# A change to a kernel

A Trainium2 kernel in raw Bass. Each change is traced through the code before it is run; then its result is given, and at the end why.

## The inputs

From the reference program:

~~~python
D_MODEL = 1024
BATCH = 1
SEQ = 512
DEPTH = 2
DEC_BATCH = 8
DEC_SEQ = 1
PAST_LEN = 2048
PAGE_SIZE = 128
N_MIXERS = 2
N_NSA_LAYERS = (DEPTH + 1) // 2
N_GLA_LAYERS = DEPTH // 2
NSA_HEADS = 16
NSA_HEAD_DIM = D_MODEL // NSA_HEADS
NSA_KV_HEADS = 4
NSA_GROUP = NSA_HEADS // NSA_KV_HEADS
NSA_Q_COLS = NSA_HEADS * NSA_HEAD_DIM
NSA_KV_COLS = 2 * NSA_KV_HEADS * NSA_HEAD_DIM
NSA_GATE_OFF = NSA_Q_COLS + 3 * NSA_KV_COLS
NSA_PROJ = NSA_GATE_OFF + 3 * NSA_HEADS
CMP_BLK = 64
SEL_BLK = 64
N_SEL = 16
WINDOW = 512
WIN_Q_BLK = 128
SEL_Q_BLK = 32
ATTN_SCALE = NSA_HEAD_DIM ** -0.5
ROPE_THETA = 10000.0
NEG_INF = -1e30
SEL_FORCE = 1e4
GLA_HEADS = 4
GLA_DK = D_MODEL // 2
GLA_DV = D_MODEL
GLA_DK_HEAD = GLA_DK // GLA_HEADS
GLA_DV_HEAD = GLA_DV // GLA_HEADS
GLA_RANK = 16
GLA_TAU = 16.0
GLA_CHUNK = 32
GLA_SCALE = GLA_DK_HEAD ** -0.5
GLA_PROJ = 2 * GLA_DK + 2 * GLA_DV + GLA_RANK
D_FF = -(-8 * D_MODEL // (3 * 256)) * 256
DN_ALPHA = (2.0 * DEPTH) ** 0.25
~~~

The reference program's inputs, by name, type and shape:

~~~text
x_prompt: float32 [1, 512, 1024]
x_sample: float32 [8, 1, 1024]
cache_cmp_kv: float32 [1, 160, 128, 2, 4, 64]
cache_slc_kv: float32 [1, 160, 128, 2, 4, 64]
cache_win_kv: float32 [1, 8, 512, 2, 4, 64]
state_gla: float32 [1, 8, 4, 128, 256]
page_table: int32 [8, 16]
nsa_w_in: float32 [1, 1024, 2608]
nsa_b_gate: float32 [1, 48]
nsa_pe_cmp: float32 [1, 64, 2, 64]
nsa_w_cmp1: float32 [1, 64, 2, 64, 64]
nsa_w_cmp2: float32 [1, 2, 64, 64]
nsa_w_out: float32 [1, 1024, 1024]
gla_w_in: float32 [1, 1024, 3088]
gla_w_gate2: float32 [1, 16, 512]
gla_b_gate2: float32 [1, 512]
gla_norm_g: float32 [1, 1024]
gla_w_out: float32 [1, 1024, 1024]
ffn_w_gu: float32 [2, 1024, 5632]
ffn_w_down: float32 [2, 2816, 1024]
ln_g: float32 [2, 2, 1024]
ln_b: float32 [2, 2, 1024]
~~~

## The kernel

This version passes the check below. Parts that the changes do not touch are left out, as marked.

~~~python
from collections import namedtuple
from contextlib import ExitStack
import numpy as np
import concourse.bass as bass
from concourse import mybir
ALU = mybir.AluOpType
ACT = mybir.ActivationFunctionType
AX = mybir.AxisListType
F32 = mybir.dt.float32
F32R = mybir.dt.float32r
I32 = mybir.dt.int32
BF16 = mybir.dt.bfloat16
U32 = mybir.dt.uint32
P = 128
D_MODEL = 1024
KT = D_MODEL // P
SEQ = 512
TILES = SEQ // P
NB = 8
NTOK = SEQ + NB
HALF = NTOK // 2
ROWS = [P] * TILES + [NB]
# ... lines 23 to 54 left out
        self.eng, self.sem, self.n = eng, sem, 0
# ... lines 56 to 76 left out
def phase_project(nc, io, ps, xT, X, S, cst):
# ... lines 78 to 85 left out
    NU = QT + 4 * len(BR)
    ROPED = list(range(QT)) + [QT, QT + 1, QT + 4, QT + 5]
    NATURAL = {QT + 6: 0, QT + 10: 1}
    with ExitStack() as ctx:
        def sb(name, shape, dt=F32):
            return ctx.enter_context(nc.sbuf_tensor(name, shape, dt))
        def sem(name):
            return cst["sems"].new(name)
# ... lines 94 to 149 left out
        def _(sp):
# ... lines 151 to 153 left out
            for u in range(NU):
# ... lines 155 to 163 left out
                if u == SPREAD0 - 1:
                    sp.wait_ge(xT_done, 2 * NT)
                    sp.dma_start(S["x_saved"], xT[:].rearrange("p k t -> p (k t)")).then_inc(xT_saved, 16)
# ... lines 167 to 189 left out
        def _(pool):
# ... lines 191 to 198 left out
            def x_low(n):
# ... lines 200 to 202 left out
                nc.gpsimd.tensor_tensor(X[1][part], xT[part], X[0][part].bitcast(F32), ALU.subtract).then_inc(xl_done, 1)
# ... lines 204 to 211 left out
            for u in range(NU):
                if u + SLOTS < NU:
                    take_low(u + SLOTS)
                if u in ROPED:
# ... lines 216 to 219 left out
                    nc.gpsimd.tensor_tensor(by_cos[:, i % 2], target(u), rope[:, 0 if u < QT else 2], ALU.mult).then_inc(cos_done, 1)
# ... lines 221 to 223 left out
        def _(pe):
# ... lines 225 to 247 left out
            def turn(br):
                pe.wait_ge(raw_done, QT + 4 * (br + 1))
                if br < 2:
                    pe.wait_ge(rope_done, QT + 2 * (br + 1))
                for t in range(NT):
                    n = br * NT + t
                    if n >= 2:
                        nat_free(pe, n - 2)
                    for f in range(4):
                        src = S["kT"][:, br, f, :] if br < 2 and f < 2 else kvT[:, f, :]
                        ins = nc.tensor.transpose(ps[0:ROWS[t], 6 + n % 2, f * P:(f + 1) * P],
                                                  src[:, t * P:t * P + ROWS[t]], cst["ident"][:])
                    ins.then_inc(nat_done, 1)
# ... lines 261 to 288 left out
        def _(act):
# ... lines 290 to 298 left out
            for n in range(2 * NT):
# ... lines 300 to 304 left out
                nc.scalar.copy(X[0][part], xT[part]).then_inc(xh_done, 1)
# ... lines 306 to 332 left out
        def _(dve):
            for n in range(2 * NT):
# ... lines 335 to 337 left out
                nc.vector.tensor_copy(xT[:, hf * 4:hf * 4 + 4, t * P:t * P + ROWS[t]], src).then_inc(xT_done, 1)
# ... lines 339 to 343 left out
            def rotate(i):
# ... lines 345 to 347 left out
                nc.vector.tensor_tensor(halves(by_sin[:, i % 2]), ps[:, 4:6, 0:HALF], halves(rope[:, 1 if i < QT else 3]),
                                        ALU.mult).then_inc(sin_done, 1)
                dve.wait_ge(sin_done, i + 1)
                dve.wait_ge(cos_done, i + 1)
                nc.vector.tensor_tensor(roped(ROPED[i]), by_sin[:, i % 2], by_cos[:, i % 2], ALU.add).then_inc(rope_done, 1)
# ... lines 353 to 359 left out
            nc.vector.tensor_tensor(gpre[:, 0:TILES, :], pg[:, 0:TILES, :], bg[:].unsqueeze(1).to_broadcast([P, TILES, 48]),
                                    ALU.add).then_inc(gate_pre, 1)
            nc.vector.tensor_tensor(gpre[0:NB, TILES, :], pg[0:NB, TILES, :], bg[0:NB, :], ALU.add).then_inc(gate_pre, 1)
# ... lines 363 to 379 left out
def phase_compress(nc, io, ps, S, cst):
# ... lines 381 to 396 left out
    with ExitStack() as ctx:
        def sb(name, shape, dt=F32):
            return ctx.enter_context(nc.sbuf_tensor(name, shape, dt))
        def sem(name):
            return cst["sems"].new(name)
# ... lines 402 to 413 left out
        rows_sp, rows_act, rows_sw = ([sem("rows_%s%d" % (n, s)) for s in range(2)] for n in ("sp", "act", "sw"))
# ... lines 415 to 507 left out
        def _(dve):
# ... lines 509 to 524 left out
            def shift_scores():
                dve.wait_ge(pm_in, 16 * 2)
                dve.wait_ge(s_done, 1)
                for t in range(TILES):
                    src = ps[:, 4 + t, :].rearrange("p (h n) -> p h n", h=HEADS)[:, :, 0:NPB]
                    nc.vector.tensor_tensor(s4[:, t], src, S["pm_add"][:, t, :].unsqueeze(1).to_broadcast([P, HEADS, NPB]),
                                            ALU.add).then_inc(s_taken, 1)
# ... lines 532 to 552 left out
            def activate(n):
# ... lines 554 to 558 left out
                if p == 0:
                    nc.vector.tensor_copy(pe_bias[own, 1:2], bank[far, 0, PEC:PEC + 1]).then_inc(bias_done, 1)
                    dve.wait_ge(bias_done, 2 * c + 1)
                    nc.vector.tensor_tensor(pe_bias[own, 0:1], bank[own, 0, PEC:PEC + 1], pe_bias[own, 1:2],
                                            ALU.add).then_inc(bias_done, 1)
# ... lines 564 to 568 left out
                nc.vector.scalar_tensor_tensor(out=pre[own, :, 0:taken(n)], in0=bank[own, :, 0:taken(n)], scalar=pe_bias[own, 0:1],
                                               in1=other[own, :, 0:taken(n)], op0=ALU.add, op1=ALU.add).then_inc(pre_done, 1)
            def finish(n):
# ... lines 572 to 578 left out
                nc.vector.tensor_tensor(hid[own, :, p * COLS:(p + 1) * COLS], pre[own, :, 0:COLS],
                                        sig[own, :, 0:COLS], ALU.mult).then_inc(hid_done, 1)
# ... lines 581 to 602 left out
        def _(pe):
# ... lines 604 to 612 left out
            def prompt_values():
                pe.wait_ge(ckx_ready, 2)
                nc.tensor.transpose(ps[0:TILES * G, 7, P:2 * P], S["ckT"][:, 1, NALL - XC:NALL],
                                    cst["ident"][:]).then_inc(vp_done, 1)
# ... lines 617 to 631 left out
                        ins = nc.tensor.transpose(ps[:, 4 + t, g * P:(g + 1) * P], sT[:, g, t * P:(t + 1) * P], cst["ident"][:])
# ... lines 633 to 662 left out
def load_pages(eng, io, S, i, step, batches, arrived, free=None):
# ... lines 664 to 689 left out
def phase_cmp_attention(nc, io, ps, S, cst):
    NPB = SEQ // BLK
    COLS = NB * PAGES * G
    with ExitStack() as ctx:
        def sb(name, shape, dt=F32):
            return ctx.enter_context(nc.sbuf_tensor(name, shape, dt))
        def sem(name):
            return cst["sems"].new(name)
# ... lines 698 to 782 left out
        def _(dve):
# ... lines 784 to 791 left out
            nc.vector.tensor_scalar(nmx[:], mxs[:], -SCALE, None, ALU.mult).then_inc(s2_ready, 1)
            dve.wait_ge(e2_done, 1)
            ch.step(nc.vector.reciprocal(sms[:], sms[:]))
            nc.vector.tensor_scalar(ss[:], ss[:], sms[:], None, ALU.mult).then_inc(p2_ready, 1)
# ... lines 796 to 813 left out
def phase_attention(nc, io, ps, X, S, cst, next_units):
# ... lines 815 to 904 left out
    with ExitStack() as ctx:
        def sb(name, shape, dt=F32):
            return ctx.enter_context(nc.sbuf_tensor(name, shape, dt))
        def sem(name):
            return cst["sems"].new(name)
# ... lines 910 to 963 left out
        def _(sp):
# ... lines 965 to 967 left out
            sp.dma_start(S["xT"][:].rearrange("p k t -> p (k t)"), S["x_saved"]).then_inc(xT_back, 16)
# ... lines 969 to 986 left out
        def _(pe):
# ... lines 988 to 1005 left out
            def turn(n, f):
                pe.wait_ge(scaled, n + 1)
                b = fill(("turn", n, f))
                for x, (a, k) in enumerate(blocks(n)[f]):
                    ins = nc.tensor.transpose(ps[:, b, x * P:(x + 1) * P], e[n % EB][:, a, k * P:(k + 1) * P],
                                              cst["ident"][:])
                ins.then_inc(fill_done, 1)
# ... lines 1013 to 1042 left out
            def keys(i, f):
# ... lines 1044 to 1047 left out
                for b in range(2):
                    for m in range(SUBP):
                        ins = nc.tensor.transpose(ps[:, at, (2 * b + m) * P:(2 * b + m + 1) * P],
                                                  ring[:, i % DEPTH, 2 * hb + b, m, j * P:(j + 1) * P], cst["ident"][:])
# ... lines 1052 to 1078 left out
            def probs(q, f):
                pe.wait_ge(exp_done, 2 * (q + 1))
                at = fill(("probs", q, f))
                if f < FILLS - 1:
                    for u in range(4):
                        k = key0(4 * f + u)
                        ins = nc.tensor.transpose(ps[:, at, u * P:(u + 1) * P], sc[:, q, k:k + P], cst["ident"][:])
                else:
                    pe.wait_ge(pn_done, 2 * (q + 1))
                    for br in range(2):
                        ins = nc.tensor.transpose(ps[0:NB, at, br * P:(br + 1) * P], pn[:, q, br, :], cst["ident"][:])
                ins.then_inc(fill_done, 1)
            def values(i):
                _, q, s = STEPS[i]
                br = 0 if s < SUB_S else 1
                out = slice(br * 256, br * 256 + 256)
# ... lines 1095 to 1112 left out
            def back(q):
                pe.wait_ge(acc_ready, 2 * (q + 1))
                nc.tensor.transpose(ps[:, fill(("back", q, 0)), 0:P], acc[:, q].rearrange("p u d -> p (u d)"),
                                    cst["ident"][:]).then_inc(fill_done, 1)
# ... lines 1117 to 1122 left out
            for kind, n, f in ORDER:
# ... lines 1124 to 1126 left out
                elif kind == "turn":
                    turn(n, f)
# ... lines 1129 to 1140 left out
        def take(eng, copy, step):
# ... lines 1142 to 1144 left out
            if kind == "turn":
# ... lines 1146 to 1161 left out
        def _(act):
            def exps(n):
                act.wait_ge(nmx_ready, n + 1)
                if n >= EB:
                    act.wait_ge(fill_done, FILL["turn", n - EB, len(blocks(n - EB)) - 1] + 1)
# ... lines 1167 to 1194 left out
        def _(dve):
# ... lines 1196 to 1203 left out
            def gate(n):
# ... lines 1205 to 1208 left out
                nc.vector.reciprocal(rg[:, n % 4], psm[:, n % 4]).then_inc(recip, 1)
                dve.wait_ge(recip, n + 1)
                g = S["gates"][:, t, :].rearrange("p (b j a r) -> p b j r a", j=2, a=2, r=R)[:, 1 + br, p // R, p % R]
                nc.vector.tensor_tensor(rg[:, n % 4], rg[:, n % 4], g, ALU.mult).then_inc(rg_ready, 1)
# ... lines 1213 to 1215 left out
            def out_low(n):
                p, t, _ = UN[n]
                dve.wait_ge(o_high, n // 2 + 1)
                part = (slice(None), p, slice(t * P, (t + 1) * P))
                dve.wait_ge(o_done, n // 2 + 1)
                nc.vector.scalar_tensor_tensor(out=X[1][part], in0=o_raw[:, n // 2 % 2], scalar=1.0,
                                               in1=X[0][part].bitcast(F32), op0=ALU.mult, op1=ALU.subtract)
            def keep_scores(i):
# ... lines 1224 to 1226 left out
                if s < SUB_S:
                    m = S["selneg"][:, q, 4 * s:4 * s + 4].unsqueeze(2).to_broadcast([P, 4, BLK])
                    nc.vector.tensor_tensor(sc[:, q, s * KW:(s + 1) * KW].rearrange("h (n l) -> h n l", l=BLK),
                                            src.rearrange("h (n l) -> h n l", l=BLK), m, ALU.add).then_inc(sc_out, 1)
# ... lines 1231 to 1240 left out
            def new_probs(q):
                for br in range(2):
                    c = (NS, KEYS)[br] - 1
                    dve.wait_ge(exp_done, 2 * q + br + 1)
                    nc.vector.tensor_scalar(pn[:, q, br, :], hot[:, q, :], sc[:, q, c:c + 1], None, ALU.mult).then_inc(pn_done, 1)
            def take_out(q):
                dve.wait_ge(pv_done, SUBS * (q + 1))
                dve.wait_ge(exp_done, 2 * (q + 1))
                ch.step(nc.vector.reciprocal(sm[:, q, :], sm[:, q, :]))
                ch.step(nc.vector.tensor_tensor(gs[:, q, :], gq[:, q, 1:3], sm[:, q, :], ALU.mult))
                ch.step(nc.vector.tensor_scalar(red[:, 1], S["ocmp"][:, q], gq[:, q, 0:1], None, ALU.mult))
                for br in range(2):
                    nc.vector.tensor_tensor(og[:, br], ps[:, SAMPLE, br * 256:br * 256 + 256]
                                            .rearrange("h (g d) -> h g d", g=G),
                                            gm[:].unsqueeze(2).to_broadcast([P, G, D]), ALU.mult).then_inc(og_done, 1)
                    dve.wait_ge(og_done, 2 * q + br + 1)
                    ch.step(nc.vector.tensor_reduce(red[:, 0], og[:, br].rearrange("h g d -> h d g"), AX.X, ALU.add))
                    for u in range(1 if br == 0 else 2):
                        ins = nc.vector.scalar_tensor_tensor(out=red[:, 1] if br == 0 else acc[:, q, u], in0=red[:, 0],
                                                             scalar=gs[:, q, br:br + 1], in1=red[:, 1], op0=ALU.mult, op1=ALU.add)
# ... lines 1261 to 1264 left out
            def take_back(q):
                step = ("back", q, 0)
                dve.wait_ge(fill_done, FILL[step] + 1)
                for low in range(2):
                    for a in range(2):
                        src = ps[own(a), bank(step), 0:P].rearrange("p (b x) -> p b x", x=32)[:, :, 0:HEADS]
                        src = src.rearrange("p b (j a r) -> p a j r b", j=2, a=2)[:, a]
                        for j in range(2):
                            part = (own(a), slice(R * j, R * j + R), slice(SEQ + q * QB, SEQ + (q + 1) * QB))
# ... lines 1274 to 1283 left out
            nc.vector.tensor_copy(unit[:], cst["ident"][:]).then_inc(above_ready, 1)
            dve.wait_ge(own_done, 1)
            nc.vector.tensor_tensor(own_gates[:], ps[:, SAMPLE, 0:QUADS * 48].rearrange("p (q b h) -> p q b h", q=QUADS, b=3),
                                    hm[:].unsqueeze(1).unsqueeze(1).to_broadcast([P, QUADS, 3, HEADS]), ALU.mult)\
                .then_inc(own_masked, 1)
            dve.wait_ge(own_masked, 1)
            nc.vector.tensor_reduce(gq[:], own_gates[:], AX.X, ALU.add).then_inc(gq_ready, 1)
# ... lines 1291 to 1309 left out
                if kind == "outs":
                    take_out(n)
Unit = namedtuple("Unit", "W col k0 kc src what m first last dst")
Final = namedtuple("Final", "y gain shift sums mean var std")
FOLD = 256
SPLIT = ((0, FOLD), (FOLD, NTOK))
G_SPLIT = ((0, 256), (256, NTOK))
LAST_ROWS = tuple((t * P, t * P + n) for t, n in enumerate(ROWS))
RAW, RING, AHEAD, BEGUN, LOADED = 4, 8, 2, 4, 6
BANK0 = 2
STAT = 6
def linear_units(W, n, src, what, dst=None):
    return [Unit(W, m * P, 0, KT, src, what, m, True, True, dst) for m in range(n)]
def gate_up_units(W, h0, nh):
    return [Unit(W, (h0 + m + up * FT) * P, 0, KT, "x", ("gate", "up")[up], m, True, True, None)
            for m in range(nh) for up in range(2)]
def down_units(W, h0, nh):
    return [Unit(W, m * P, h0, nh, "h", "res", m, h0 == 0, h0 + nh == FT, None) for m in range(KT)]
class Walk:
    def __init__(self, stages, bounds, begun):
        self.units, self.passes, self.norms, self.first = [], [], [], []
        for s, (units, head, tail) in enumerate(stages):
# ... lines 1332 to 1345 left out
        self.end = {p: i for i, p in enumerate(self.passes)}
# ... lines 1347 to 1349 left out
        self.others = [i - g for i, g in enumerate(self.gates)]
# ... lines 1351 to 1354 left out
        u, hf = self.passes[i]
        return [u + RING] if hf == 1 and u + RING < len(self.units) else []
    def hidden_at(self, u, k, hf):
        stage = max(s for s, at in enumerate(self.first) if at <= u)
        return self.ups[self.end[(self.first[stage - 1] + 2 * k + 1, hf)]] + 1
    def norm_at(self, i, after):
        return [n for n, (_, _, e) in enumerate(self.norms) if min(e + after, self.n - 1) == i]
def folded_product(nc, bank, high, low, parts, k, n, at=None):
    at = k if at is None else at
    nc.tensor.matmul(bank[:, 0:2 * FOLD].rearrange("p (a n) -> p a n", a=2), high, parts[2][:, :, at, 0:FOLD],
                     start=(k == 0), stop=False)
    return nc.tensor.matmul(bank[:, FOLD:2 * FOLD], low, parts[0][:, at, 0:FOLD], start=False, stop=(k == n - 1))
# ... lines 1367 to 1376 left out
def phase_trunk(nc, io, ps, cst, name, xT, X, H, stages, bounds, store, early=0, cast=0, begun=0, moved=None, then=None):
    walk = Walk(stages, bounds, begun)
    units, passes, norms = walk.units, walk.passes, walk.norms
    NU, NPASS, NNORM = len(units), walk.n, len(norms)
    if store is not None:
        NNORM -= 2
        before_last, first_half = norms[NNORM - 1][2], norms[NNORM][2]
        norms = norms[:NNORM]
    TURN = -NU % RING if then is not None else 0
    hidden_read = max(i for i, (u, _) in enumerate(passes) if units[u].src == "h")
    src = {"x": X, "h": H}
    bank0 = BANK0 if begun else 0
    with ExitStack() as ctx:
        def sb(n, shape, dt=F32):
            return ctx.enter_context(nc.sbuf_tensor(n + "_" + name, shape, dt))
        def sem(n):
            return cst["sems"].new(n + "_" + name)
# ... lines 1394 to 1396 left out
        sq = sb("ln_sq", [P, KT, NTOK - FOLD])
        total = sb("ln_sum", [P, 2, NTOK - FOLD])
        sd = sb("ln_sd", [P, NTOK - FOLD])
        sg, h = sb("silu", [P, 4, NTOK - FOLD]), sb("h", [P, 4, NTOK - FOLD])
        whole = sb("whole", [P, 2, FOLD])
        high_done, low_done, mm_done = sem("w_high"), sem("w_low"), sem("mm")
        silu_done, out_done, hh_done, hl_done = sem("silu"), sem("out"), sem("h_high"), sem("h_low")
        dve_own, gate_sum = sem("dve_own"), sem("gate_sum")
# ... lines 1405 to 1410 stand in the diff
        def arrived(u):
            return sum(64 if paired(units[v]) else 16 for v in range(u % RAW, u + 1, RAW))
        def high(u):
            s = (u + TURN) % RING
            return cst["w_high"][:, s] if s < AHEAD else (kept if s < BEGUN else own)[:, s - AHEAD, 0]
# ... lines 1416 to 1426 left out
            return SPLIT[hf][1] - SPLIT[hf][0]
        def cols(hf):
            return slice(*SPLIT[hf])
        def norm_at(i, after):
# ... lines 1431 to 1436 stand in the diff
            return ps[:, (i + bank0) % STAT, 0:width(passes[i][1])]
        def both_parts(i):
            return ps[:, (i + bank0) % STAT, 0:2 * FOLD].rearrange("p (a n) -> p n a", a=2)
        def gates_folded(i):
            return sum(walk.kind[j] == "gate" and passes[j][1] == 0 for j in range(i + 1))
        def made(eng, i):
            if i < begun:
                eng.wait_ge(cst["pre_mm"], i + 1)
            else:
                eng.wait_ge(mm_done, i + 1 - begun)
        def gain(n):
# ... lines 1448 to 1455 left out
        def _(sp):
            if store is not None:
                for dst, table in ((store.gain, "ln_g"), (store.shift, "ln_b")):
                    sp.dma_start(dst[:], io[table][1, 1:2, :].to_broadcast([P, D_MODEL])).then_inc(y_tabs, 16)
            for u, t in enumerate(units):
# ... lines 1461 to 1465 left out
                if moved is not None and u % MOVE == 0 and u // MOVE <= len(moved[1]):
                    sp.dma_start(*moved[1][u // MOVE - 1]).then_inc(moved[0], 16)
            if then is not None:
                split(sp, NU - 1)
                for u in range(RAW):
                    load_unit(sp, raw, cst["w_in"][then[0]], u, then[1][u])
                made(sp, hidden_read)
                for dst, src in then[2]:
                    sp.dma_start(dst, src).then_inc(cst["tabs_in"], 16)
            if moved is not None:
                sp.wait_ge(moved[0], 16 * len(moved[1]))
            if store is not None:
                for t in range(len(ROWS)):
                    sp.wait_ge(y_done, t + 1)
                    o = io["y_p"][0, t * P:(t + 1) * P, :] if t < TILES else io["y_s"][:, 0, :]
                    sp.dma_start(o, store.y[t][0:ROWS[t], :]).then_inc(y_out, 16)
                sp.wait_ge(y_out, 16 * len(ROWS))
        @block.gpsimd
        def _(pool):
            def take_low(u):
                k = units[u].kc
# ... lines 1487 to 1489 left out
            for i in range(-1, NPASS):
                for n in norm_at(i, 5):
                    c = cols(norms[n][1])
                    for k in range(KT):
                        pool.wait_ge(xh_done, n * KT + k + 1)
                        nc.gpsimd.tensor_tensor(X[1][:, k, c], xT[:, k, c], X[0][:, k, c].bitcast(F32),
                                                ALU.subtract).then_inc(xl_done, 1)
                for u in walk.cast_at(i):
                    if u >= cast:
                        take_low(u)
            if then is not None:
# ... lines 1501 to 1505 left out
        def _(pe):
            def mean_of(n):
                w = width(norms[n][1])
                pe.wait_ge(sum_done, (KT - 1) * (n + 1))
                if n:
                    pe.wait_ge(centred, 2 * n)
                nc.tensor.matmul(ps[:, STAT, 0:w], cst["mean"][:], total[:, norms[n][1], 0:w], start=True,
                                 stop=True).then_inc(mean_done, 1)
            def var_of(n):
# ... lines 1515 to 1518 left out
                nc.tensor.matmul(ps[:, STAT + 1, 0:w], cst["mean"][:], sq[:, 0, 0:w], start=True,
                                 stop=True).then_inc(var_done, 1)
            def turn(t):
                if t == 0:
# ... lines 1523 to 1537 stand in the diff
                    if passes[i][1] == hf and units[passes[i][0]].src == "x":
                        fresh[i] = n
                        break
            for i, (u, hf) in enumerate(passes):
                t = units[u]
                for n, (_, _, e) in enumerate(norms):
# ... lines 1544 to 1547 left out
                if store is not None and i in (first_half + 3, first_half + 5):
                    turn((i - first_half - 3) // 2)
# ... lines 1550 to 1553 left out
                if i >= STAT:
                    j = i - STAT
                    if walk.kind[j] == "gate":
                        pe.wait_ge(silu_done, walk.gates[j + 1])
                    else:
                        pe.wait_ge(out_done, walk.others[j + 1])
                c = cols(hf)
                for k in range(t.kc):
                    at = t.k0 + k if t.src == "x" else k
                    if t.src == "h" and t.m == 0:
                        pe.wait_ge(hl_done, walk.hidden_at(u, k, hf))
# ... lines 1565 to 1567 left out
                    if hf == 0:
                        ins = folded_product(nc, ps[:, (i + bank0) % STAT], high(u)[:, k, :], low(u)[:, k, :], a, k, t.kc, at)
# ... lines 1570 to 1572 left out
                    ins = nc.tensor.matmul(psum(i), low(u)[:, k, :], a[0][:, at, c], start=False, stop=(k == t.kc - 1))
                ins.then_inc(mm_done, 1)
            for n, (_, _, e) in enumerate(norms):
                if e + 2 >= NPASS:
                    mean_of(n)
# ... lines 1578 to 1585 stand in the diff
                k = units[u].kc
                if u >= RING:
                    made(act, walk.end[(u - RING, 1)])
                act.wait_ge(w_in[u % RAW], arrived(u))
                nc.scalar.copy(high(u)[:, 0:k], raw[:, u % RAW, 0:k]).then_inc(high_done, 1)
            def silu(i):
                g, w = walk.gates[i], width(passes[i][1])
# ... lines 1593 to 1596 left out
                made(act, i)
# ... lines 1598 to 1600 left out
            def hidden_high(i):
                u, hf = passes[i]
                j = walk.ups[i]
                act.wait_ge(out_done, walk.others[i + 1])
                nc.scalar.copy(H[0][:, units[u].m, cols(hf)], h[:, j % 4, 0:width(hf)]).then_inc(hh_done, 1)
            def shift_of(n, k):
                x = xT[:, k, cols(norms[n][1])]
                act.wait_ge(scaled, n * KT + k + 1)
# ... lines 1609 to 1625 stand in the diff
                                     scale=1.0 / D_MODEL).then_inc(y_std, 1)
            for i in range(-1, NPASS):
                if i >= 0 and walk.kind[i] == "gate":
                    silu(i)
                if i >= 0 and walk.kind[i] == "up":
                    hidden_high(i)
                for n in norm_at(i, 1):
                    w, c = width(norms[n][1]), cols(norms[n][1])
                    for q in range(2):
# ... lines 1635 to 1637 left out
                        nc.scalar.activation(sq[:, 4 * q:4 * q + 4, 0:w], xT[:, 4 * q:4 * q + 4, c], ACT.Square)\
                            .then_inc(squared, 1)
                for u in walk.cast_at(i):
                    if u >= cast:
                        round_high(u)
                if store is not None and first_half + 3 <= i <= first_half + 6:
                    (turned, deviation)[(i - first_half - 3) % 2]((i - first_half - 3) // 2)
                for n in norm_at(i, 4):
# ... lines 1646 to 1649 left out
                    nc.scalar.activation(sd[:, 0:w], ps[:, STAT + 1, 0:w], ACT.Sqrt, bias=cst["eps"][:])\
                        .then_inc(std_done, 1)
                    for k in range(KT + 1):
                        if k < KT:
                            shift_of(n, k)
                        if k:
                            act.wait_ge(normed, n * KT + k)
                            nc.scalar.copy(X[0][:, k - 1, c], xT[:, k - 1, c]).then_inc(xh_done, 1)
            if then is not None:
                for u in range(AHEAD):
                    made(act, walk.end[(last_in(u), 1)])
# ... lines 1661 to 1672 stand in the diff
            def after(ins):
                nonlocal steps
                steps += 1
                ins.then_inc(dve_own, 1)
                dve.wait_ge(dve_own, steps)
            def mean_by_token(t):
                r = slice(0, rows_of(t))
# ... lines 1680 to 1698 stand in the diff
                if t.what == "gate" and hf == 0:
                    g = walk.gates[i]
                    made(dve, i)
                    if g >= 4:
                        dve.wait_ge(hl_done, g - 3)
                    nc.vector.tensor_reduce(sg[:, g % 4, 0:w], both_parts(i), AX.X, ALU.add).then_inc(gate_sum, 1)
                elif t.what == "up":
                    j = walk.ups[i]
                    up = psum(i)
                    if hf == 0:
                        made(dve, i)
                        up = whole[:, 0]
                        if walk.others[i]:
                            dve.wait_ge(out_done, walk.others[i])
                        after(nc.vector.tensor_reduce(up, both_parts(i), AX.X, ALU.add))
                    dve.wait_ge(silu_done, j + 1)
                    made(dve, i)
                    if j >= 4:
                        dve.wait_ge(hl_done, j - 3)
                    nc.vector.tensor_tensor(h[:, j % 4, 0:w], sg[:, j % 4, 0:w], up, ALU.mult).then_inc(out_done, 1)
# ... lines 1719 to 1721 left out
                elif t.what == "copy":
                    made(dve, i)
                    if hf == 0:
                        nc.vector.tensor_reduce(t.dst[:, t.m, c], both_parts(i), AX.X, ALU.add).then_inc(out_done, 1)
                    else:
                        nc.vector.tensor_copy(t.dst[:, t.m, c], psum(i)).then_inc(out_done, 1)
                elif t.what == "res":
                    made(dve, i)
                    x = xT[:, t.m, c]
                    add = psum(i)
                    if hf == 0:
                        add = whole[:, 1]
                        if walk.others[i]:
                            dve.wait_ge(out_done, walk.others[i])
                        after(nc.vector.tensor_reduce(add, both_parts(i), AX.X, ALU.add))
                    if t.first:
                        ins = nc.vector.scalar_tensor_tensor(out=x, in0=x, scalar=ALPHA, in1=add, op0=ALU.mult,
                                                             op1=ALU.add)
# ... lines 1740 to 1746 stand in the diff
                        nc.vector.scalar_tensor_tensor(out=total[:, hf, 0:w],
                                                       in0=xT[:, 0, c] if t.m == 1 else total[:, hf, 0:w], scalar=1.0,
                                                       in1=x, op0=ALU.mult, op1=ALU.add).then_inc(sum_done, 1)
                        sums += 1
                for n in norm_at(i, 1):
                    w, c = width(norms[n][1]), cols(norms[n][1])
                    dve.wait_ge(mean_done, n + 1)
                    for q in range(2):
                        x = xT[:, 4 * q:4 * q + 4, c]
                        nc.vector.tensor_tensor(x, x, wide(ps[:, STAT, 0:w], 4), ALU.subtract).then_inc(centred, 1)
                for n in norm_at(i, 2):
                    w = width(norms[n][1])
                    dve.wait_ge(squared, 2 * n + 2)
                    for q, half in enumerate((4, 2, 1)):
                        nc.vector.scalar_tensor_tensor(out=sq[:, 0:half, 0:w], in0=sq[:, 0:half, 0:w], scalar=1.0,
                                                       in1=sq[:, half:2 * half, 0:w], op0=ALU.mult, op1=ALU.add)\
# ... lines 1763 to 1765 left out
                if store is not None and first_half + 4 <= i <= first_half + 7:
                    (mean_by_token, normed_by_token)[(i - first_half) % 2]((i - first_half - 4) // 2)
                for n in norm_at(i, 4):
                    w, c = width(norms[n][1]), cols(norms[n][1])
                    dve.wait_ge(std_done, n + 1)
                    after(nc.vector.reciprocal(sd[:, 0:w], sd[:, 0:w]))
                    for k in range(KT):
                        x = xT[:, k, c]
# ... lines 1774 to 1785 stand in the diff
    CPT = P // CH
    SS, EARLY, LOW0, LM = 6, 3, 3072, 32
    SLOTS = CPT + 1
    NR = len(r_units)
    KV = [(t, hp) for t in range(TILES) for hp in range(2)]
# ... lines 1791 to 1811 left out
    for t in range(TILES):
# ... lines 1813 to 1826 left out
        ORDER += [("o", t), ("sq", t)]
# ... lines 1828 to 1844 left out
    with ExitStack() as ctx:
        def sb(name, shape, dt=F32):
            return ctx.enter_context(nc.sbuf_tensor("g_" + name, shape, dt))
        def sem(name):
            return cst["sems"].new("g_" + name)
# ... lines 1850 to 1853 left out
        v = sb("v", [P, NT, D_MODEL])
# ... lines 1855 to 1868 left out
        HI, LO = slice(0, NB), slice(32, 32 + NB)
        vs = nc.alloc_sbuf_tensor_at("g_vs", [32 + NB, D_MODEL], F32R, offset=att_at)
# ... lines 1871 to 1893 left out
        squared, std, rstd, silu, xh_done, xl_done, s_squared, s_std, s_rstd, sxh_done = (
            sem(n) for n in ("squared", "std", "rstd", "silu", "xh", "xl", "s_squared", "s_std", "s_rstd", "sxh"))
# ... lines 1896 to 1910 left out
        def bank(step, f=0):
# ... lines 1912 to 1927 left out
        def left(ins, step, f=0):
# ... lines 1929 to 1932 left out
        def cols(t):
            return slice(t * P, t * P + ROWS[t])
# ... lines 1935 to 1975 left out
        def _(pool):
# ... lines 1977 to 1982 left out
            for step in ORDER:
# ... lines 1984 to 1992 left out
                if kind in ("gate", "sgate"):
                    at = cols(n) if kind == "gate" else slice(SEQ, NTOK)
# ... lines 1995 to 2004 left out
        def _(pe):
# ... lines 2006 to 2012 left out
            def project(i):
# ... lines 2014 to 2017 left out
                c = slice(*G_SPLIT[hf])
# ... lines 2019 to 2024 left out
            def low_rank():
                pe.wait_ge(cst["tabs_in"], 16)
                for f, c in enumerate((slice(0, SEQ), slice(SEQ, NTOK))):
                    at = fill(("low", 0), f)
                    for kk in range(KT):
                        j = kk % (P // LM)
                        ins = nc.tensor.matmul(ps[LM * j:LM * j + LM, at, 0:c.stop - c.start], wl[:, kk, :], xT[:, kk, c],
# ... lines 2032 to 2050 left out
                    ins = nc.tensor.transpose(ps[0:ROWS[t], at, x * P:(x + 1) * P], vT[:, 4 * c + x, cols(t)], cst["ident"][:])
# ... lines 2052 to 2074 left out
                    ins = nc.tensor.transpose(ps[:, at, h * P:(h + 1) * P], ks[:, h, cols(t)], cst["ident"][:])
# ... lines 2076 to 2124 left out
                        ins = nc.tensor.transpose(ps[:, at, x * P:(x + 1) * P], on[:, t % 2, h, dv:dv + P], cst["ident"][:])
# ... lines 2126 to 2130 left out
                    ins = nc.tensor.transpose(ps[:, at, dv * P:(dv + 1) * P], osn[:, dv * P:(dv + 1) * P], cst["ident"][:])
# ... lines 2132 to 2175 left out
        def _(act):
# ... lines 2177 to 2181 left out
            for step in ORDER:
                kind, n = step
                if kind == "pass":
                    u, hf = PASSES[n]
                    if n not in BY_DVE:
                        act.wait_ge(mm_done, n + 1)
                        nc.scalar.copy(r[:, u, slice(*G_SPLIT[hf])], ps[:, n % 2, 0:width(n)]).then_inc(r_act, 1)
# ... lines 2189 to 2229 left out
                elif kind == "sq":
# ... lines 2231 to 2242 left out
                    nc.scalar.activation(rs[:, n], ssq[:, n], ACT.Sqrt, bias=cst["eps"][:], scale=1.0 / 256).then_inc(std, 1)
# ... lines 2244 to 2277 left out
        def _(dve):
# ... lines 2279 to 2297 left out
            for step in ORDER:
# ... lines 2299 to 2316 left out
                elif kind == "pass" and n in BY_DVE:
                    u, hf = PASSES[n]
                    dve.wait_ge(mm_done, n + 1)
                    nc.vector.tensor_copy(r[:, u, slice(*G_SPLIT[hf])], ps[:, n % 2, 0:width(n)]).then_inc(r_dve, 1)
# ... lines 2321 to 2344 left out
                elif kind == "scale_k":
                    dve.wait_ge(en_done, 1)
                    nc.vector.tensor_tensor(ki[:], ki[:], k, ALU.mult).then_inc(k_ready, 1)
                elif kind == "scale_end":
                    dve.wait_ge(ed_done, 1)
                    nc.vector.tensor_tensor(ks, ks, k, ALU.mult).then_inc(ks_ready, 1)
                elif kind == "s":
                    b, c = n // 2, n % 2
                    dve.wait_ge(spread, n + 1)
                    for h in (2 * c, 2 * c + 1):
                        dve.wait_ge(decayed, GH * b + h + 1)
                        nc.vector.scalar_tensor_tensor(out=sst[b % SS][:, h],
                                                       in0=ps[:, SPREAD + n % 3, (h % 2) * 256:(h % 2) * 256 + 256],
                                                       scalar=T["qk"][:, GH + h, SEQ + b:SEQ + b + 1], in1=sst[b % SS][:, h],
                                                       op0=ALU.mult, op1=ALU.add).then_inc(s_done, 1)
                elif kind == "qd":
                    dve.wait_ge(qd_zero, 1)
                    diag = qd[:].rearrange("p h b x -> p h (b x)")[:, :, 0:NB * 33 - 32:33]
                    nc.vector.tensor_scalar(diag, T["qk"][:, 0:GH, SEQ:NTOK], GSCALE, None, ALU.mult).then_inc(qd_ready, 1)
                elif kind == "vs":
                    nc.vector.tensor_tensor(pick[:], cst["ident"][0:LO.stop, HI].unsqueeze(2).to_broadcast([LO.stop, NB, P]),
                                            cst["ident"][0:LO.stop, LO].unsqueeze(2).to_broadcast([LO.stop, NB, P]),
                                            ALU.add).then_inc(pick_ready, 1)
# ... lines 2368 to 2370 left out
                elif kind == "sfin":
                    dve.wait_ge(s_std, 1)
                    nc.vector.reciprocal(rs[:, NT - 1, 0:1], rs[:, NT - 1, 0:1]).then_inc(s_rstd, 1)
                    dve.wait_ge(s_rstd, 1)
                    nc.vector.tensor_scalar(osn[:], ps[:, SO, 0:256], rs[:, NT - 1, 0:1], None, ALU.mult).then_inc(so_out, 1)
# ... lines 2376 to 2397 left out
                elif kind == "rec":
                    dve.wait_ge(std, n + 1)
                    nc.vector.reciprocal(rs[:, n], rs[:, n]).then_inc(rstd, 1)
# ... lines 2401 to 2411 left out
def shape_tables():
# ... lines 2413 to 2415 left out
    turn = (spot[None, :] * np.tile(inv, 4)[:, None]).astype(np.float32)
# ... lines 2417 to 2449 left out
def build(nc, io):
    with ExitStack() as top:
        def sb(name, shape, dt=F32):
            return top.enter_context(nc.sbuf_tensor(name, shape, dt))
        ps = top.enter_context(nc.psum_tensor("ps", [P, 8, 512], F32))
        cst = {"ident": sb("ident", [P, P]), "in": top.enter_context(nc.semaphore("consts_in")), "n": 16,
# ... lines 2456 to 2463 left out
        with nc.Block() as block:
            @block.sync
            def _(sp):
                sp.dma_start(cst["ident"][:], io["ident_tab"]).then_inc(cst["in"], 16)
        S = {"next_pages": {}}
        cst["mean"] = sb("mean_mat", [P, P])
# ... lines 2470 to 2472 left out
        with nc.Block() as block, nc.sbuf_tensor("vec_rows", [VECS, P], F32) as rows, \
# ... lines 2474 to 2482 left out
            def _(pe):
                pe.wait_ge(cst["in"], cst["n"])
                pe.wait_ge(vec_in, 16 * 4)
                nc.tensor.transpose(ps[:, 0, 0:VECS], rows[:], cst["ident"][0:VECS, 0:VECS]).then_inc(vec_tr, 1)
# ... lines 2487 to 2500 left out
        xT = sb("xT", [P, KT, NTOK])
# ... lines 2502 to 2605 left out
~~~

## The check

Each version is built for the chip and then run in the instruction-level simulator with its race detector on. The run must end, and the outputs must be finite and agree with the reference within bounds. A version can fail by a data race, a semaphore race, a deadlock, NaN or inf, wrong values, a read of memory that it has not written, or a refusal by the build. The simulator fills memory that was never written with NaN and refuses most reads of bytes that still belong to an earlier tile.

## Change 1, to the kernel above

~~~diff
--- before.py
+++ after.py
@@ -1405,6 +1405,7 @@
         sum_done, mean_done, centred, squared, folded, var_done, std_done, scaled, normed, xh_done, xl_done = (
             sem(n) for n in ("ln_sum", "ln_mean", "ln_centred", "ln_squared", "ln_folded", "ln_var", "ln_std",
                              "ln_scaled", "ln_normed", "x_high", "x_low"))
+        y_mm = sem("y_mm")
         tr_done, y_sum, y_mean, y_sq, y_std, y_rstd, y_part, y_done, y_tabs, y_out = (
             sem(n) for n in ("ytr", "y_sum", "y_mean", "y_sq", "y_std", "y_rstd", "y_part", "y_done", "y_tabs", "y_out"))
         block = ctx.enter_context(nc.Block())
@@ -1431,6 +1432,8 @@
             return [n for n in walk.norm_at(i, after) if n < NNORM]
         def y_bank(t, f):
             return (6, 6, 6, 0, 2)[t] + f
+        def whole_bank(t):
+            return ps[0:rows_of(t), y_bank(t, 0):y_bank(t, 0) + 2, :].rearrange("p b n -> p (b n)")
         def rows_of(t):
             return LAST_ROWS[t][1] - LAST_ROWS[t][0]
         def psum(i):
@@ -1523,15 +1526,33 @@
                     pe.wait_ge(centred, 2 * NNORM)
                     pe.wait_ge(std_done, NNORM)
                     pe.wait_ge(out_done, walk.others[first_half + 1])
-                elif t == 2:
-                    pe.wait_ge(out_done, walk.others[NPASS])
-                if 1 <= t <= 2:
-                    pe.wait_ge(y_sum, 2 * t)
+                if t == 1:
+                    pe.wait_ge(y_sum, 2)
                 for f in range(2):
                     for k in range(4):
                         ins = nc.tensor.transpose(ps[0:rows_of(t), y_bank(t, f), k * P:(k + 1) * P],
                                                   xT[:, 4 * f + k, slice(*LAST_ROWS[t])], cst["ident"][:])
                     ins.then_inc(tr_done, 1)
+            def turned_part(t, some):
+                for k in some:
+                    ins = nc.tensor.transpose(ps[0:rows_of(t), y_bank(t, k // 4), k % 4 * P:(k % 4 + 1) * P],
+                                              xT[:, k, slice(*LAST_ROWS[t])], cst["ident"][:])
+                return ins
+            def last_turns():
+                pe.wait_ge(y_sum, 4)
+                pe.wait_ge(out_done, walk.others[NPASS] - 1)
+                turned_part(2, range(KT - 1))
+                pe.wait_ge(out_done, walk.others[NPASS])
+                turned_part(2, range(KT - 1, KT)).then_inc(tr_done, 1)
+                turned_part(3, range(KT // 2))
+                pe.wait_ge(sum_done, (KT - 1) * (NNORM + 1))
+                for t in (2, 3, 4):
+                    r = slice(LAST_ROWS[t][0] - FOLD, LAST_ROWS[t][1] - FOLD)
+                    ins = nc.tensor.matmul(ps[0:rows_of(t), STAT - 2, t:t + 1], total[:, 1, r], cst["mean"][:, 0:1],
+                                           start=True, stop=True)
+                ins.then_inc(y_mm, 1)
+                turned_part(3, range(KT // 2, KT)).then_inc(tr_done, 1)
+                turned_part(4, range(KT)).then_inc(tr_done, 1)
             fresh = {}
             for n, (_, hf, e) in enumerate(norms):
                 for i in range(e + 1, NPASS):
@@ -1578,8 +1599,7 @@
                 if e + 5 >= NPASS:
                     var_of(n)
             if store is not None:
-                for t in range(2, len(ROWS)):
-                    turn(t)
+                last_turns()
         @block.scalar
         def _(act):
             def round_high(u):
@@ -1609,17 +1629,21 @@
                 nc.scalar.activation(x, x, ACT.Identity, bias=shift(n)[:, k:k + 1]).then_inc(normed, 1)
             def turned(t):
                 r = slice(0, rows_of(t))
-                if t == 2:
-                    made(act, NPASS - 1)
                 for f in range(2):
                     act.wait_ge(tr_done, 2 * t + f + 1)
                     nc.scalar.activation(store.y[t][r, f * 512:(f + 1) * 512], ps[r, y_bank(t, f), :], ACT.Copy,
                                          accum_out=store.sums[r, t, f:f + 1]).then_inc(y_sum, 1)
             def deviation(t):
                 r = slice(0, rows_of(t))
-                act.wait_ge(y_mean, t + 1)
+                y = store.y[t][r, :]
+                if t >= 2:
+                    act.wait_ge(tr_done, t + 3)
+                    y = whole_bank(t)
+                act.wait_ge(y_mean, (1, 2, 3, 3, 4)[t])
                 act.wait_ge(folded, 3 * NNORM)
-                nc.scalar.activation(sq[r].rearrange("p k n -> p (k n)")[:, 0:D_MODEL], store.y[t][r, :], ACT.Square,
+                if t:
+                    act.wait_ge(y_sq, t)
+                nc.scalar.activation(sq[r].rearrange("p k n -> p (k n)")[:, 0:D_MODEL], y, ACT.Square,
                                      bias=store.mean[r, t:t + 1], accum_out=store.var[r, t:t + 1]).then_inc(y_sq, 1)
                 act.wait_ge(y_sq, t + 1)
                 nc.scalar.activation(store.std[r, t:t + 1], store.var[r, t:t + 1], ACT.Sqrt, bias=cst["eps"][r],
@@ -1661,12 +1685,8 @@
                     act.wait_ge(cst["w_in"][then[0]][u], 16)
                     nc.scalar.copy(cst["w_high"][:, u], raw[:, u]).then_inc(cst["pre_high"][then[0]], 1)
             if store is not None:
-                turned(2)
-                turned(3)
-                deviation(2)
-                turned(4)
-                deviation(3)
-                deviation(4)
+                for t in (2, 3, 4):
+                    deviation(t)
         @block.vector
         def _(dve):
             steps = 0
@@ -1680,19 +1700,34 @@
                 dve.wait_ge(y_sum, 2 * t + 2)
                 nc.vector.tensor_scalar(store.mean[r, t:t + 1], store.sums[r, t, 0:1], store.sums[r, t, 1:2],
                                         -1.0 / D_MODEL, ALU.add, ALU.mult).then_inc(y_mean, 1)
-            def normed_by_token(t):
+            def means_by_token():
+                dve.wait_ge(y_mm, 1)
+                nc.vector.tensor_scalar(store.mean[:, 2:4], ps[:, STAT - 2, 2:4], -1.0, None, ALU.mult).then_inc(y_mean, 1)
+                r = slice(0, rows_of(4))
+                nc.vector.tensor_scalar(store.mean[r, 4:5], ps[r, STAT - 2, 4:5], -1.0, None, ALU.mult).then_inc(y_mean, 1)
+            def centred_by_token(t):
+                r = slice(0, rows_of(t))
+                y = store.y[t][r, :]
+                if t == 0:
+                    dve.wait_ge(y_tabs, 32)
+                if t >= 2:
+                    dve.wait_ge(tr_done, t + 3)
+                dve.wait_ge(y_mean, (1, 2, 3, 3, 4)[t])
+                nc.vector.scalar_tensor_tensor(out=y, in0=whole_bank(t) if t >= 2 else y, scalar=store.mean[r, t:t + 1],
+                                               in1=store.gain[r, :], op0=ALU.add, op1=ALU.mult).then_inc(y_part, 1)
+            def scaled_by_token(t):
                 r = slice(0, rows_of(t))
                 y = store.y[t][r, :]
                 dve.wait_ge(y_std, t + 1)
                 nc.vector.reciprocal(store.std[r, t:t + 1], store.std[r, t:t + 1]).then_inc(y_rstd, 1)
-                if t == 0:
-                    dve.wait_ge(y_tabs, 32)
-                nc.vector.scalar_tensor_tensor(out=y, in0=y, scalar=store.mean[r, t:t + 1], in1=store.gain[r, :],
-                                               op0=ALU.add, op1=ALU.mult).then_inc(y_part, 1)
                 dve.wait_ge(y_rstd, t + 1)
                 dve.wait_ge(y_part, t + 1)
                 nc.vector.scalar_tensor_tensor(out=y, in0=y, scalar=store.std[r, t:t + 1], in1=store.shift[r, :],
                                                op0=ALU.mult, op1=ALU.add).then_inc(y_done, 1)
+            def normed_by_token(t):
+                dve.wait_ge(y_sq, t + 1)
+                centred_by_token(t)
+                scaled_by_token(t)
             sums = 0
             for i, (u, hf) in enumerate(passes):
                 t, w, c = units[u], width(hf), cols(hf)
@@ -1740,7 +1775,7 @@
                     else:
                         ins = nc.vector.tensor_tensor(x, x, add, ALU.add)
                     ins.then_inc(out_done, 1)
-                    if t.last and t.m and (store is None or i <= before_last):
+                    if t.last and t.m and (store is None or i <= before_last or hf == 1):
                         dve.wait_ge(out_done, walk.others[i + 1])
                         if t.m > 1:
                             dve.wait_ge(sum_done, sums)
@@ -1774,12 +1809,13 @@
                         nc.vector.scalar_tensor_tensor(out=x, in0=x, scalar=gain(n)[:, k:k + 1], in1=sd[:, 0:w],
                                                        op0=ALU.mult, op1=ALU.mult).then_inc(scaled, 1)
             if store is not None:
-                mean_by_token(2)
-                mean_by_token(3)
-                normed_by_token(2)
-                mean_by_token(4)
-                normed_by_token(3)
-                normed_by_token(4)
+                means_by_token()
+                centred_by_token(2)
+                centred_by_token(3)
+                scaled_by_token(2)
+                centred_by_token(4)
+                scaled_by_token(3)
+                scaled_by_token(4)
 def phase_gla(nc, io, ps, xT, X, T, cst, r_units, next_units):
     NT = len(ROWS)
     NCH = SEQ // CH
~~~

### Trace

1. The diff, hunk by hunk.
 - New semaphore `y_mm`.
 - `whole_bank(t)` views two adjacent PSUM banks as `[rows, 1024]`.
 - PE `turn` now serves only t = 0, 1. `turned_part` and `last_turns` transpose t = 2, 3, 4 and run three one-column matmuls into bank `STAT - 2` = 4.
 - The PE tail calls `last_turns()`.
 - ACT `turned` loses `made(act, NPASS - 1)`. `deviation` reads PSUM for t >= 2 and has new waits.
 - The ACT tail becomes three deviations.
 - DVE gets `means_by_token`, `centred_by_token` and `scaled_by_token`. `normed_by_token` first waits on `y_sq`.
 - The running-sum condition gains `or hf == 1`, and the DVE tail is reordered.

2. Banks. `y_bank` gives t=0, 1, 2 banks 6,7; t=3 banks 0,1; t=4 banks 2,3. The means use bank 4. Passes use `(i + bank0) % 6`, so banks 0 to 5. Could the early transposes of t=2 hit a pass bank still being read? They go to 6,7 only. The last readers there are ACT `turned(1)`, closed by `pe.wait_ge(y_sum, 4)` (two increments each for t=0 and 1), and the norm statistics, whose last reads `turn(0)` waited for through `centred` and `std_done`.

3. Is xT ready for `turned_part(2, range(KT - 1))`? The wait is `out_done >= others[NPASS] - 1`, which is every DVE result but that of the last pass. That pass writes chunk 7, columns 256:520. The transposes read chunks 0 to 6, columns 256:384. Chunk 7 follows the full count. The accesses are disjoint, and then ordered.

4. Banks 0, 1, 2, 3, 4 are written after `out_done >= others[NPASS]`. DVE reads of pass results have finished. ACT reads of gate banks precede `silu_done`, which the DVE waited for before each "up" result. These writes are ordered.

5. The sums. `before_last` is the end of norm NNORM-1. The last stage's hf=1 passes with m = 1..7 now add seven `sum_done` increments. hf=0 of the last stage stays excluded. The total is 7*NNORM + 7, equal to `(KT - 1) * (NNORM + 1)`. At m=1 `in0` is xT chunk 0, so `total[:, 1]` is started afresh. m=2 waits for `sums`, and m=7 adds the last chunk. Can the m=1 write overtake PE's older read in `mean_of(NNORM-1)`? The DVE waited `mean_done, n + 1` for that norm before centring it. Ordered.

6. Mean matmuls. t=2 reads total columns 0:128, t=3 128:256, t=4 256:264, within a width of 264. The stationary operand is [128, rows], the moving one `cst["mean"][:, 0:1]`, and the output [rows, 1]. `mean_of` uses the same matrix as stationary to put the mean on every partition, so its column 0 holds the mean's weights. Each matmul starts and stops alone. A later start in bank 4 clears bits and not data, as the Trainium skill's PSUM page states, so columns 2 and 3 survive. The DVE reads columns 2:4 on all 128 rows and column 4 on 8 rows, exactly what was written.

7. `y_mean`: t=0 gives 1, t=1 gives 2, the pair 2,3 gives 3, and t=4 gives 4. The table `(1, 2, 3, 3, 4)` matches on both engines. The sign is -1.0, as the old -1/D_MODEL gave, and `op0=ALU.add` uses it.

8. `tr_done`: turn(0) ends at 2 and turn(1) at 4. `last_turns` gives 5 (t=2), 6 (t=3), 7 (t=4). Both consumers wait `t + 3`: 5, 6, 7. The uncounted first half of t=3 precedes the increment on the same PE queue, whose matmuls complete in program order.

9. `y_sq`: each deviation waits t, then increments to t+1. That closes the reuse of `sq` by consecutive ACT writes. `y_part` runs 1, 2, then 3, 4 before `scaled_by_token(2)` waits for 3. `centred(4)` makes 5, and the last two waits are 4 and 5. `y_rstd`, `y_std` and `y_done` keep order 0 to 4, so SP's stores see the right tile.

10. Deadlock? PE `last_turns` needs y_sum 4 from ACT inside its pass loop, then DVE's last sum. The DVE tail needs only `y_mm` and then `tr_done`. ACT's tail needs `y_mean` and `tr_done`. For t=0 the DVE's new `y_sq >= 1` needs ACT `deviation(0)`, which needs `y_mean >= 1`, issued one step before. No cycle.

11. Removed waits. `made(act, NPASS - 1)` guarded ACT's first write of `store.y[2]`. The first writer is now `centred_by_token(2)` on DVE, behind `tr_done >= 5`, which PE raises after every pass matmul. Those in turn needed the cast weights. What `store.y` shares bytes with is left out. For t < 2 the in-place write of `store.y` while ACT squares it is closed by `dve.wait_ge(y_sq, t + 1)`. For t >= 2 ACT no longer reads `store.y`, so that write is free.

12. Operands. ACT and DVE read two contiguous banks. The DVE instruction has one PSUM tensor, with gain and scalar in SBUF, and its output is SBUF fp32. The `tensor_scalar` from PSUM bank 4 is also legal. `store.sums` for t >= 2 is neither written nor read.

13. What orders `deviation(2)` on ACT against `centred_by_token(2)` on DVE? Both wait `tr_done >= 5` and `y_mean >= 3`, and both read banks 6,7, all rows. Nothing orders them. The same holds for t=3 on banks 0,1. The Trainium skill's PSUM page says two engines on one bank and quadrant at once collide on silicon, reads against reads included. For a data race by bytes there is no writer: PE writes neither pair again. Whether the simulator's detector counts two reads as a conflict is not shown in the code, so this stays an open risk.

14. Numerically the mean is the same quantity summed in another order, in fp32. The variance still uses `Square` with bias -mean, so differences should be at rounding level.

15. Weighing: counts, banks, shapes and byte-level orderings all close. The riskiest new access is the pair of unordered PSUM reads in step 13. `tr_done, t + 3` closes each of them against PE's writes, but nothing separates them from each other. If the detector treats read-read bank sharing as a conflict, the failure is B on every schedule. Otherwise the version should pass, and a pass is the somewhat likelier forecast.

Verdict before the run: it passes the check (chance of passing: 62 in 100).

### Result

The version failed with a data race.

~~~text
PsumBankConflict: PSUM bank conflict (core 0): Activation READ(ps) and the earlier DVE READ(ps) both use PSUM bank 6, partitions 0-31, and nothing orders them: the earlier instruction is DVE instruction #1410 and engine Activation is only synchronized with DVE instructions through #1408.
Prior Instruction I-27316 : DVE TensorScalarPtr wait:S[y_mean_t1]>=3 out=[dt.float32@y_late_14789_set:[[3072, 128], [1, 1024]]] in=[dt.float32@ps_set+3072:[[4096, 128], [1, 1024]], dt.float32@y_mean_set+2:[[5, 128], [1, 1]], dt.float32@y_gain_14790_set:[[1024, 128], [1, 1024]]] op0=AluOpType.add reverse0=False op1=AluOpType.mult reverse1=False apply_transpose=False is_tensor_scalar_addr=False is_scalar_tensor_tensor=True is_tensor_tensor_scan=False negate_second_output=False  update:S[y_part_t1]++1
Current Instruction I-26538 : ACT Activation wait:S[y_sq_t1]>=2 out=[dt.float32@ln_sq_t1_set:[[2112, 128], [1, 1024]], dt.float32@y_var_set+2:[[5, 128], [1, 1]]] in=[dt.float32@ps_set+3072:[[4096, 128], [1, 1024]], dt.float32@y_mean_set+2:[[5, 128], [1, 1]], 1, 0] func=ActivationFunctionType.Square  update:S[y_sq_t1]++1
~~~

## Trying a fix

Step 13 found this: the unordered pair is ACT's Square in `deviation(2)` and DVE #1410 in `centred_by_token(2)`, both reading bank 6. The repair must order each pair for t = 2, 3, 4; the DVE wait covers all three and delays no deviation.

~~~diff
--- before.py
+++ after.py
@@ -1713,4 +1713,5 @@
                 if t >= 2:
                     dve.wait_ge(tr_done, t + 3)
+                    dve.wait_ge(y_sq, t + 1)
                 dve.wait_ge(y_mean, (1, 2, 3, 3, 4)[t])
                 nc.vector.scalar_tensor_tensor(out=y, in0=whole_bank(t) if t >= 2 else y, scalar=store.mean[r, t:t + 1],
~~~

Each Square raises `y_sq` to t + 1 after its PSUM read, so DVE reads the same banks only afterwards. ACT's tail needs nothing from DVE past `means_by_token`, so no cycle forms. Neighbouring tiles use separate bank pairs: 6 and 7, 0 and 1, 2 and 3. The remaining risk is a later fault hidden by this one, likely in bytes that `store.y` shares with left-out buffers. A pass is clearly likelier. Chance of passing: 88 in 100.

The patched version passed the check.

The run confirms that ordering each centring behind its tile's Square removes the conflict; the patched version was not run on a chip. The patch cures the fault, and `tr_done` is now a redundant wait there. It gives up overlapping Square and centring of one tile. A `y_part` wait in `deviation` for t >= 2 could order the pairs instead; that was not run. The bytes `store.y` may share were a guess at left-out lines.

## Why change 1 failed

The deciding rule is bank by quadrant: two engines must be ordered there, reads included. The check enforces it, as the message shows, and the Trainium skill's PSUM page states it. Before the change only ACT's `turned` read the transposed tile from PSUM. It copied the tile to `store.y`, which both engines then used in SBUF. By the same page the fault can show on a chip too: two such reads that overlap in time raise `PSUM_COLLISION` and mostly return wrong data.

The trace in hindsight. Step 13 found the exact pair, and even cited reads colliding with reads, then left it as "an open risk" because the detector's rule "is not shown in the code". Step 15 turned that into a forecast of a pass. The rule that step 13 cited was enough to decide against the version, since the printed waits already showed the pair to be unordered.

Step 13 also stopped at t = 3. `deviation(4)` and `centred_by_token(4)` share banks 2 and 3 in the same unordered way. The patched version orders that pair too, since `dve.wait_ge(y_sq, t + 1)` stands under `if t >= 2`. Step 12 tested the operands of each engine singly, so its approval of both engines reading the banks said nothing about them together.

Step 10 says that the DVE tail needs only `y_mm` and then `tr_done`. That is false, since `scaled_by_token` also waits for `y_std` from ACT. Its finding of no cycle still holds, because ACT's deviations wait for nothing that follows those waits. The counts in steps 7 to 9 hold.

To carry over. When a change lets ScalarE and VectorE read a PSUM tile directly instead of an SBUF copy, look for a wait, or a chain of waits, that orders the two reads themselves, for every tile. A shared wait on the producer does not order them, and on one bank and quadrant two unordered reads by different engines conflict.
